# A change to a kernel

A Trainium2 kernel in Tile. Each change is traced through the code before it is run; then its result is given, and at the end why.

## The inputs

From the reference program:

~~~python
D_MODEL = 1024
BATCH = 1
SEQ = 512
DEPTH = 2
GRID_W = 64
CTX_LEN = 256
EPS = 1e-6
NA_HEADS = 8
NA_HEAD_DIM = 64
NA_WIDTH = NA_HEADS * NA_HEAD_DIM
NA_WIN_R = 8
NA_WIN_C = 16
NA_QBLOCK_C = 16
NA_KBAND_C = NA_QBLOCK_C + NA_WIN_C
POOL_WINDOWS = (2, 4, 8, 16)
POOL_GROUP = 128
POOL_WIDTH = POOL_GROUP * len(POOL_WINDOWS)
MLA_HEADS = 8
MLA_NOPE = 64
MLA_ROPE = 32
MLA_V = 64
MLA_Q_RANK = 512
MLA_KV_RANK = 256
MLA_QBLOCK = 128
ROPE_BASE = 10000.0
N_BRANCH = 3
BRANCH_W = 512
D_FF = 2816
CONV_W = 3
IN_SIZES = (NA_WIDTH, NA_WIDTH, NA_WIDTH, POOL_WIDTH, MLA_Q_RANK, MLA_KV_RANK, MLA_ROPE, N_BRANCH * D_MODEL)
IN_COLS = 3 * NA_WIDTH + POOL_WIDTH + MLA_Q_RANK + MLA_KV_RANK + MLA_ROPE + N_BRANCH * D_MODEL
kernel_name = 'hybrid_dit_na_pool_mla_block'
_drawn_inputs = setup_inputs
def setup_inputs(seed: int = 0) -> dict:
    key = jax.random.key(seed)
    ks = jax.random.split(key, 24)
    f32 = jnp.float32
    def nrm(k, shape, s):
        return jax.random.normal(k, shape, f32) * s
    def gain(k, n):
        return 1.0 + 0.05 * jax.random.normal(k, (DEPTH, n), f32)
    return {
        'x': nrm(ks[0], (BATCH, SEQ, D_MODEL), 1.0),
        'c': nrm(ks[1], (BATCH, D_MODEL), 1.0),
        'ctx': nrm(ks[2], (BATCH, CTX_LEN, D_MODEL), 1.0),
        'c_ctx': nrm(ks[3], (D_MODEL,), 1.0),
        'w_ada': nrm(ks[4], (DEPTH, D_MODEL, 6 * D_MODEL), 0.5 * D_MODEL ** -0.5),
        'b_ada': nrm(ks[5], (DEPTH, 6 * D_MODEL), 0.02),
        'norm_pre1': gain(ks[6], D_MODEL),
        'norm_post1': gain(ks[7], D_MODEL),
        'norm_pre2': gain(ks[8], D_MODEL),
        'norm_post2': gain(ks[9], D_MODEL),
        'w_in': nrm(ks[10], (DEPTH, D_MODEL, IN_COLS), D_MODEL ** -0.5),
        'na_rpb': nrm(ks[11], (DEPTH, NA_HEADS, 2 * NA_WIN_R - 1, 2 * NA_WIN_C - 1), 0.1),
        'pool_w': nrm(ks[12], (DEPTH, len(POOL_WINDOWS), POOL_GROUP, POOL_GROUP), POOL_GROUP ** -0.5),
        'pool_scale': 1.0 + 0.1 * jax.random.normal(ks[13], (DEPTH, POOL_WIDTH), f32),
        'mla_q_norm': gain(ks[14], MLA_Q_RANK),
        'w_uq': nrm(ks[15], (DEPTH, MLA_Q_RANK, MLA_HEADS * (MLA_NOPE + MLA_ROPE)), MLA_Q_RANK ** -0.5),
        'mla_kv_norm': gain(ks[16], MLA_KV_RANK),
        'w_ukv': nrm(ks[17], (DEPTH, MLA_KV_RANK, MLA_HEADS * (MLA_NOPE + MLA_V)), MLA_KV_RANK ** -0.5),
        'w_branch': nrm(ks[18], (DEPTH, N_BRANCH, BRANCH_W, D_MODEL), BRANCH_W ** -0.5),
        'w_o': nrm(ks[19], (DEPTH, D_MODEL, D_MODEL), D_MODEL ** -0.5),
        'w_up': nrm(ks[20], (DEPTH, D_MODEL, 2 * D_FF), D_MODEL ** -0.5),
        'conv_w': nrm(ks[21], (DEPTH, CONV_W, 2 * D_FF), CONV_W ** -0.5),
        'conv_b': nrm(ks[22], (DEPTH, 2 * D_FF), 0.02),
        'w_down': nrm(ks[23], (DEPTH, D_FF, D_MODEL), D_FF ** -0.5),
    }
def setup_inputs(seed=0):
    import zlib
    import numpy as np
    out = dict(_drawn_inputs(seed))
    spreads = {}
    factors = {'norm_post1': 2.743,
     'norm_post2': 2.789,
     'na_rpb': 8.0,
     'mla_q_norm': 8.0,
     'mla_kv_norm': 8.0,
     'conv_b': 5.55}
    for name, (base, spread) in spreads.items():
        noise = np.random.default_rng([zlib.crc32(name.encode()), seed]).standard_normal(out[name].shape)
        drawn = base * np.exp(spread * noise) if base else spread * noise
        out[name] = jnp.asarray(drawn.astype(out[name].dtype))
    for name, factor in factors.items():
        out[name] = (out[name] * factor).astype(out[name].dtype)
    return out
~~~

## The kernel

This version passes the check below. Parts that the changes do not touch are left out, as marked.

~~~python
import math
from contextlib import ExitStack
import concourse.bass as bass
import concourse.tile as tile
from concourse import mybir
from concourse.masks import make_identity
F32 = mybir.dt.float32
F32R = mybir.dt.float32r
AF = mybir.ActivationFunctionType
ALU = mybir.AluOpType
AX = mybir.AxisListType
PSUM = bass.MemoryType.PSUM
DRAM = bass.MemoryType.DRAM
D = 1024
KD = 8
SX = 512
SC = 256
NL = 2
EPS = 1e-6
FF = 2816
NFT = FF // 128
NEG = -1.0e30
HP = 100
BC = 704
PACE0, PACE1 = 12000.0, 6000.0
POOL_NORM = ()
# ... lines 27 to 33 stand in the diff
NWIN = 47
BIAS_OF_BLOCK = (0, 1, 1, 2)
BAND0 = (0, 8, 24, 32)
class Need:
    def __init__(self, reads=(), takes=(), at=0.0):
        self.reads, self.takes, self.at = reads, takes, at
class Sched:
    HOP = 230.0
    SLACK = 1500.0
    def __init__(self):
        self.t = 0.0
        self.ready, self.last, self.slots, self.slot_of = {}, {}, {}, {}
        self.busy = {}
        self.npool, self.by = 0, {}
        self.back, self.end = None, 0.0
    def pool(self, pool, bufs):
        return _Pool(self, pool, bufs)
    def took(self, key, bufs, name):
        sl = self.slots.setdefault(key, [])
        war = 0.0
        if len(sl) >= bufs:
            old = min(sl, key=lambda x: self.last.get(x, 0.0))
            sl.remove(old)
            war = self.last.get(old, 0.0)
        sl.append(name)
        self.ready[name] = self.last[name] = war
    def free_at(self, key, bufs):
        sl = self.slots.get(key, [])
        return 0.0 if len(sl) < bufs else min(self.last.get(x, 0.0) for x in sl) + self.HOP
    def put(self, eng, start, dur):
        q = self.busy.setdefault(eng, [])
        while len(q) > 40:
            q.pop(0)
        lo = q[0][0] if q else 0.0
        start = max(start, lo)
        for n, (a, b) in enumerate(q):
            if start + dur <= a:
                q.insert(n, (start, start + dur))
                return start + dur
            start = max(start, b)
        q.append((start, start + dur))
        return start + dur
    def op(self, eng, dur, outs, ins, late=0.0):
        t = 0.0
        for x in ins + outs:
            if x in self.ready:
                t = max(t, self.ready[x] + (120.0 if self.by.get(x) == eng else 200.0))
        e = self.end = self.put(eng, t, dur)
        for x in ins + outs:
            if x in self.ready:
                self.last[x] = max(self.last[x], e)
        for x in outs:
            if x in self.ready:
                self.ready[x], self.by[x] = e + late, eng
    def pe(self, dur, out, ins):
        for x in ins:
            if x in self.ready:
                self.t = max(self.t, self.ready[x] + self.HOP)
        if out in self.ready:
            self.t = max(self.t, self.ready[out])
        self.t += dur
        for x in ins + [out]:
            if x in self.ready:
                self.last[x] = max(self.last[x], self.t)
        if out in self.ready:
            self.ready[out], self.by[out] = self.t, "T"
    def when(self, w):
        t = w.at
        for x in w.reads:
            t = max(t, self.ready.get(x.name, 0.0) + self.HOP + self.SLACK)
        for p, tag, bufs in w.takes:
            t = max(t, p.free_at(tag, bufs))
        return t
    def step(self, u):
        w = next(u[3])
        u[2] = w if callable(w) or isinstance(w, Need) else self.t + w
    def run(self, gens):
        live = [[p, n, 0.0, g] for n, (p, g) in enumerate(gens)]
        while live:
            best = None
            for u in live + ([self.back] if self.back else []):
                w = u[2]
                if callable(w):
                    if not w():
                        continue
# ... lines 119 to 142 left out
class _Pool:
    def __init__(self, sch, pool, bufs):
        self.sch, self.pool, self.bufs = sch, pool, bufs
        sch.npool += 1
        self.id = sch.npool
    def tile(self, shape, dt, tag=None, bufs=None, name=None):
        kw = {} if bufs is None else {"bufs": bufs}
        t = self.pool.tile(shape, dt, tag=tag or name, name=name, **kw)
        self.sch.took((self.id, tag or name), bufs or self.bufs, t.name)
        return t
    def free_at(self, tag, bufs):
        return self.sch.free_at((self.id, tag), bufs or self.bufs)
class _Eng:
# ... lines 156 to 158 left out
    def __getattr__(self, op):
        f = getattr(self.eng, op)
        def call(*a, **kw):
            r = f(*a, **kw)
            outs, ins, n, psum, ptr = [], [], 0, False, 0
            for k, v in list(enumerate(a)) + list(kw.items()):
                if hasattr(v, "shape") and hasattr(v, "name"):
                    (outs if k in ("out", "accum_out", 0) else ins).append(v.name)
                    m = 1
                    for d in v.shape[1:]:
# ... lines 169 to 172 left out
            if self.key == "D":
                self.sch.op("D", 4.0 * n * kw["out"].shape[0] / DRATE, outs, ins, 2000.0)
# ... lines 175 to 185 left out
class _NC:
    def __init__(self, sch, nc):
        self.vector = _Eng(sch, "V", nc.vector)
        self.scalar = _Eng(sch, "A", nc.scalar)
        self.gpsimd = _Eng(sch, "P", nc.gpsimd)
        self.sync = _Eng(sch, "D", nc.sync)
        self.tensor = nc.tensor
def body(tc, I, out):
    sch = Sched()
    nc = _NC(sch, tc.nc)
    es = ExitStack()
    def mm(out, lhsT, rhs, start, stop):
        n = 1
        for d in rhs.shape[1:]:
            n *= d
        sch.pe(max(n, 256) * 0.4167 + 2.5 if rhs.dtype == F32R else max(n, 16) * 1.667, out.name, [lhsT.name, rhs.name])
        nc.tensor.matmul(out=out, lhsT=lhsT, rhs=rhs, start=start, stop=stop)
    def tr(out, in_):
        sch.pe(109, out.name, [in_.name])
        nc.tensor.transpose(out=out, in_=in_, identity=ident)
    const = es.enter_context(tc.tile_pool(name="const", bufs=1))
    dram = es.enter_context(tc.tile_pool(name="dram", bufs=1, space=DRAM))
    wp = sch.pool(es.enter_context(tc.tile_pool(name="wp", bufs=1)), 1)
    sm = es.enter_context(tc.tile_pool(name="sm", bufs=8))
    ad = es.enter_context(tc.tile_pool(name="ad", bufs=1))
    psum = {}
    pes = [ExitStack()]
    def psum_pools(name, nmm, n1):
        pes[0].close()
        pes[0] = ExitStack()
        psum["mm"] = sch.pool(pes[0].enter_context(tc.tile_pool(name="mm" + name, bufs=nmm, space=PSUM, reuse_waits="tile")), nmm)
        if n1:
            psum["p1"] = sch.pool(pes[0].enter_context(tc.tile_pool(name="p1" + name, bufs=n1, space=PSUM, reuse_waits="tile")), n1)
    class _P:
        def __init__(self, k):
            self.k = k
        def tile(self, *a, **kw):
            return psum[self.k].tile(*a, **kw)
        def free_at(self, tag, bufs):
            return psum[self.k].free_at(tag, bufs)
    pmm, ps1 = _P("mm"), _P("p1")
    MM, P1 = (pmm, "mm", None), (ps1, "p1", None)
    psum_pools("h", 3, 2)
    man = ExitStack()
    man.enter_context(tc.manual_schedule(engines={mybir.EngineType.PE}))
    ident = const.tile([128, 128], F32, name="ident")
    make_identity(tc.nc, ident)
    ones = const.tile([128, 128], F32, name="ones")
    nc.vector.memset(ones, 1.0)
    sel = const.tile([128, 4], F32, name="sel")
    nc.vector.memset(sel, 0.0)
    nc.vector.memset(sel[:, 0:1], 1.0)
    nc.vector.memset(sel[:, 3:4], 1.0)
    mhalf = const.tile([128, 8], F32, name="mhalf")
    nc.vector.memset(mhalf, -0.5)
    rope_c = const.tile([128, 768], F32, name="rope_c")
    xs = [dram.tile([SX, D], F32, name=f"xs{i}") for i in range(3)]
    cs = [dram.tile([SC, D], F32, name=f"cs{i}") for i in range(2)]
    moda = [dram.tile([2, 6 * D], F32, name=f"moda{i}") for i in range(NL)]
    accd = [dram.tile([8, 128, 768], F32, name=f"accd{i}") for i in range(NL)]
    gated = [dram.tile([8, 128, 768], F32, name=f"gated{i}") for i in range(NL)]
    cnt = {"lo": 0}
    def split(src, n, hi, lo, eng=None, scale=None):
        if scale is not None:
            nc.scalar.activation(out=hi, in_=src, func=AF.Copy, scale=scale)
            nc.vector.scalar_tensor_tensor(out=lo, in0=src, scalar=scale, in1=hi.bitcast(F32),
                                           op0=ALU.mult, op1=ALU.subtract)
            return
        nc.scalar.copy(out=hi, in_=src)
        cnt["lo"] += 1
        e = eng or (nc.gpsimd if cnt["lo"] % 3 == 0 else nc.vector)
        e.tensor_sub(out=lo, in0=src, in1=hi.bitcast(F32))
    class W:
        def __init__(self, src, shape, scale=None):
            self.src, self.shape, self.scale = src, shape, scale
            self.raw = self.w = None
            self.n = 1
            for s_ in shape:
                self.n *= s_
        def dma(self):
# ... lines 266 to 277 stand in the diff
                else:
                    r = lambda t: t[:, :n].rearrange("p (a k c) -> p a k c", a=self.shape[0], k=self.shape[1])
                self.w, self.whi, self.wlo = (r(hi), r(lo)), hi, lo
            return self.w
    def dense(tasks):
        ws = []
        for w, _ in tasks:
            if w is not None and w not in ws:
                ws.append(w)
        pos = {id(w): n for n, w in enumerate(ws)}
        def ahead(n):
            for m in range(n, min(n + 2, len(ws))):
                ws[m].dma()
            if n < len(ws):
                ws[n].prep()
        ahead(0)
        seen = set()
        for w, g in tasks:
            if w is not None:
                w.prep()
                if id(w) not in seen:
                    seen.add(id(w))
                    ahead(pos[id(w)] + 1)
                yield Need([w.whi, w.wlo], [MM])
            yield from g(w.w if w is not None else None)
    def parts(T):
        return [(0, SX), (SX, T)] if T > SX else [(0, T)]
    def mm3(ps, w, mov, nk, T):
        (wh, wl), (mh, ml) = w, mov
        n = 0
        for k in range(nk):
            for ww, mv in ((wh, ml), (wh, mh), (wl, mh)):
                for a, b in parts(T):
                    mm(out=ps[:, a:b], lhsT=ww[:, k, :], rhs=mv[:, k, a:b], start=n == 0, stop=n == 3 * nk - 1)
                n += 1
            if k < nk - 1:
                yield 0
    def evac(ps, hi, lo, scale=None):
        if scale is None:
            nc.scalar.copy(out=hi, in_=ps)
            nc.vector.tensor_sub(out=lo, in0=ps, in1=hi.bitcast(F32))
        else:
            nc.scalar.activation(out=hi, in_=ps, func=AF.Copy if isinstance(scale, float) else AF.Identity, scale=scale)
            nc.vector.scalar_tensor_tensor(out=lo, in0=ps, scalar=scale, in1=hi.bitcast(F32),
                                           op0=ALU.mult, op1=ALU.subtract)
    def rstd_of(ss, ss2=None):
        r = sm.tile([128, 1], F32, tag="rstd", name="rstd")
        nc.gpsimd.tensor_scalar(out=r, in0=ss, scalar1=1.0 if ss2 is None else ss2, scalar2=D * EPS,
                                op0=ALU.mult if ss2 is None else ALU.add, op1=ALU.add)
        nc.gpsimd.tensor_tensor(out=r, in0=r, in1=mhalf[:, 0:1], op=ALU.pow)
        return r
    st = const.tile([128, 8, 2], F32, name="st")
    tch = sm.tile([128, 16], F32, tag="tch", bufs=2, name="tch")
    cin = sm.tile([128, 16], F32, tag="cin", bufs=1, name="cin")
    nc.sync.dma_start(out=cin, in_=I["c2"])
    nc.scalar.activation(out=tch, in_=cin, func=AF.Tanh, scale=0.5)
    nc.vector.scalar_tensor_tensor(out=tch, in0=tch, scalar=1.0, in1=cin, op0=ALU.add, op1=ALU.mult)
    nc.vector.tensor_scalar_mul(out=st.rearrange("p k s -> p (k s)"), in0=tch, scalar1=0.5)
    def ada_end(l, ch, ps, ns):
        sec, half = ch // 2, ch % 2
        gain = {1: "norm_pre1", 2: "norm_post1", 4: "norm_pre2", 5: "norm_post2"}.get(sec)
        cols = slice(ch * 512, (ch + 1) * 512)
        bt = ad.tile([2, 512], F32, tag="adab", bufs=1, name="adab")
        nc.sync.dma_start(out=bt, in_=I["b_ada2"][l, :, cols])
        rt = ad.tile([2, 512], F32, tag="adar", bufs=1, name="adar")
        nc.vector.tensor_add(out=rt, in0=ps[0:2, :], in1=bt)
        if gain is not None:
            gt = ad.tile([2, 512], F32, tag="adag", bufs=1, name="adag")
            nc.sync.dma_start(out=gt, in_=I[gain][l, :, half * 512:(half + 1) * 512])
            nc.gpsimd.tensor_scalar(out=gt, in0=gt, scalar1=32.0, scalar2=None, op0=ALU.mult)
            add = 1.0 if sec in (1, 4) else 0.0
            nc.vector.scalar_tensor_tensor(out=rt, in0=rt, scalar=add, in1=gt, op0=ALU.add, op1=ALU.mult)
        nc.sync.dma_start(out=moda[l][0:ns, cols], in_=rt[0:ns])
    def ada_raw(l, ch, q):
        raw = wp.tile([128, 1024], F32, tag="raw", bufs=3, name="rawa")
        nc.sync.dma_start(out=raw, in_=I["w_ada"][l, ch, q])
        return raw
    def ada_back(items, pace):
        for l, ch, ns in items:
            accs = [ad.tile([128, 512], F32, tag="adacc", bufs=2, name="adacc") for _ in range(ns)]
            for q in range(4):
                raw = ada_raw(l, ch, q)
                yield Need([raw])
                for k in (2 * q, 2 * q + 1):
                    w = raw[:, (k % 2) * 512:(k % 2 + 1) * 512]
                    for s in range(ns):
                        sc = st[:, k, s:s + 1]
# ... lines 365 to 372 left out
            for s in range(ns):
                mm(out=ps[0:2, :], lhsT=sel[:, 2 * s:2 * s + 2], rhs=accs[s], start=s == 0, stop=s == ns - 1)
# ... lines 375 to 391 left out
            ps = ps1.tile([128, 512], F32, tag="p1", name="hps")
            for k in range(4):
                tr(ps[:, k * 128:(k + 1) * 128], t[:, (4 * g + k) * 128:(4 * g + k + 1) * 128])
            pv = ps.rearrange("p (k c) -> p k c", k=4)
            evac(pv, hhi[:, 4 * g:4 * g + 4, tt * 128:(tt + 1) * 128], hlo[:, 4 * g:4 * g + 4, tt * 128:(tt + 1) * 128])
    def softmax_tail(P, n, s):
        r = sm.tile([128, 1], F32, tag="rs", name="rs")
        nc.vector.reciprocal(out=r, in_=s)
        nc.vector.tensor_scalar_mul(out=P[:, :n], in0=P[:, :n], scalar1=r)
    def transpose_n(P, n):
        ps = ps1.tile([128, 512], F32, tag="p1", name="tps")
        for i in range(n):
            tr(ps[:, i * 128:(i + 1) * 128], P[:, i * 128:(i + 1) * 128])
        return ps
    def first2(w0, w1, mov, T, dst):
        ws = (w0.prep(), w1.prep())
        for _ in ws:
            dst.append(pmm.tile([128, 1024], F32, tag="mm", name="f2ps"))
        bounds = [(a, a + 256) for a in range(0, T, 256)]
        n = [0, 0]
        for a, b in bounds:
            tts = range(a // 128, b // 128)
            yield lambda: all(t in tokens for t in tts)
            yield Need(at=max(tokens[t] for t in tts) + sch.HOP)
            for q in range(2):
                (wh, wl), (mh, ml) = ws[q], mov
                c = 0
                for k in range(8):
                    for ww, mv in ((wh, ml), (wh, mh), (wl, mh)):
                        mm(out=dst[q][:, a:b], lhsT=ww[:, k, :], rhs=mv[:, k, a:b], start=c == 0, stop=c == 23)
                        c += 1
                yield 0
    tokens = {}
    def token_chain(g, tt):
        yield from g
        tokens[tt] = sch.end
    SIDES = ("left", "right")
    hes = ExitStack()
    hp = hes.enter_context(tc.tile_pool(name="hp0", bufs=1, side="left", reuse_waits="tile"))
    hhi = hp.tile([128, KD, 768], F32R, tag="hhi", name="hhi")
    hlo = hp.tile([128, KD, 768], F32R, tag="hlo", name="hlo")
    f2 = []
    with tc.tile_pool(name="pre0", bufs=1, side="right", reuse_waits="tile") as pre:
        pre = sch.pool(pre, 1)
        sel34 = pre.tile([34, 2], F32, name="sel34")
        nc.vector.memset(sel34, 0.0)
        nc.vector.tensor_copy(out=sel34[0:2], in_=ident[0:2, 0:2])
        nc.vector.tensor_copy(out=sel34[32:34], in_=ident[32:34, 32:34])
        st34 = pre.tile([128, 8, 34], F32R, name="st34")
        nc.gpsimd.memset(st34.bitcast(F32), 0.0)
        nc.vector.tensor_copy(out=st34[:, :, 0:2], in_=st)
        nc.vector.tensor_sub(out=st34[:, :, 32:34], in0=st, in1=st34[:, :, 0:2].bitcast(F32))
        adac = pre.tile([128, 3, 8], F32, name="adac")
        nc.sync.dma_start(out=adac, in_=I["ada_c"])
        nc.vector.tensor_scalar(out=adac[:, 0], in0=adac[:, 0], scalar1=32.0, scalar2=None, op0=ALU.mult)
        nc.vector.tensor_scalar(out=adac[:, 1], in0=adac[:, 1], scalar1=1.0, scalar2=None, op0=ALU.add)
        NRAW = 5
        xnt = pre.tile([128, KD, 768], F32, tag="xnt", name="xnt")
        raws, xin = {}, {}
        def raw_load(n):
            if n < 16:
                raws[n] = pre.tile([128, 1024], F32, tag="raw0", bufs=NRAW, name="raw0")
                nc.sync.dma_start(out=raws[n], in_=I["w_ada0"][n // 2, n % 2])
        def x_load(i):
            xin[i] = pre.tile([128, D], F32, tag="xt", bufs=6, name="xt")
            src, r = (I["x"], i) if i < 4 else (I["ctx"], i - 4)
            nc.sync.dma_start(out=xin[i], in_=src[r * 128:(r + 1) * 128, :])
        w0 = [W(I["w_in"][0, W_U + 3 - n], (8, 128)) for n in range(2)]
        for f, n in START:
            (raw_load, x_load, lambda n: w0[n].dma())[f](n)
        ahl, evs, col = {}, {}, {}
        def x_prep(i):
            xt = xin[i]
            ss = sm.tile([128, 1], F32, tag="ss", name="ss")
            sq = pre.tile([128, D], F32, tag="sq", name="sq")
            nc.scalar.activation(out=sq, in_=xt, func=AF.Square, accum_out=ss)
            r = rstd_of(ss)
            nc.vector.tensor_scalar_mul(out=xt, in0=xt, scalar1=r)
        def x_turn(i):
# ... lines 471 to 481 stand in the diff
                ahl[n] = hi, lo
        def ada_mm(n):
            if n >= 16:
                return
            b, q = n // 2, n % 2
            if q == 0:
                evs[b] = [ps1.tile([128, 512], F32, tag="p1", name="adaps")]
# ... lines 489 to 508 stand in the diff
            for s in range(2):
                c = slice(0, SX) if s == 0 else slice(SX, 768)
                A, B = ab[:, s:s + 1], ab[:, 2 + s:3 + s]
                nc.scalar.activation(out=hhi[:, b, c], in_=xnt[:, b, c], func=AF.Identity, scale=A, bias=B)
                nc.vector.tensor_scalar(out=xnt[:, b, c], in0=xnt[:, b, c], scalar1=A, scalar2=B, op0=ALU.mult, op1=ALU.add)
                nc.vector.tensor_sub(out=hlo[:, b, c], in0=xnt[:, b, c], in1=hhi[:, b, c].bitcast(F32))
        def u_mm(b):
            if b == 0:
                f2.extend(pmm.tile([128, 1024], F32, tag="mm", name="f2ps") for _ in range(2))
            for c in (slice(0, SX), slice(SX, 768)):
                for q in range(2):
                    wh, wl = w0[q].prep()
                    for n, (ww, mv) in enumerate(((wh, hhi), (wl, hhi), (wh, hlo))):
                        mm(out=f2[q][:, c], lhsT=ww[:, b, :], rhs=mv[:, b, c], start=b + n == 0, stop=b + n == 9)
        ada_split(0)
# ... lines 524 to 556 stand in the diff
        last = l == NL - 1
        TA = 768
        TQ = SX if last else 768
        NTT = TQ // 128
        h = (hhi, hlo)
        sA, sB = SIDES if l == 0 else SIDES[::-1]
        def pool_(st_, name, side, bufs=1):
            return sch.pool(st_.enter_context(tc.tile_pool(name=f"{name}{l}", bufs=bufs, side=side, reuse_waits="tile")), bufs)
        def win(i, scale=None):
            return W(I["w_in"][l, i], (8, 128), scale)
        if l == 0:
            nc.sync.dma_start(out=rope_c, in_=I["rope_c"])
        gn = sm.tile([128, 10], F32, tag="gn", bufs=2, name="gn")
        nc.sync.dma_start(out=gn, in_=I["gains"][l])
        qn, kvn, pscale = gn[:, 0:4], gn[:, 4:6], gn[:, 6:10]
        nc.vector.tensor_scalar_mul(out=qn, in0=qn, scalar1=ATT_SCALE)
        def gate(w, tgt):
            ps = pmm.tile([128, 1024], F32, tag="mm", name="gps")
            yield from mm3(ps, w, h, 8, TQ)
            nc.scalar.activation(out=tgt, in_=ps[:, :TQ], func=AF.Tanh, scale=0.5)
        def branch(w, o, tg):
            ps = pmm.tile([128, 1024], F32, tag="mm", name="mps")
            yield from mm3(ps, w, o, 4, TQ)
            return nc.vector.scalar_tensor_tensor(out=tg, in0=tg, scalar=1.0, in1=ps[:, :TQ], op0=ALU.add, op1=ALU.mult)
        OFF = ((16, 0, SX), (16 + SX + 16, SX, SC))
        NP = 16 + SX + 16 + (SC + 16 if not last else 0)
        strs = OFF[:1] if last else OFF
        pbe = ExitStack()
        pb = pool_(pbe, "pb", sB)
        ophi = pb.tile([128, 4, TQ], F32R, tag="ophi", name="ophi")
        oplo = pb.tile([128, 4, TQ], F32R, tag="oplo", name="oplo")
        pool_d = {}
        def pool_u(g, ps=None):
            def run(w):
                p = ps
                if p is None:
                    p = pmm.tile([128, 1024], F32, tag="mm", name="ups")
                    yield from mm3(p, w, h, 8, TQ)
                eng = nc.vector if g > 1 else nc.gpsimd
                u = pb.tile([128, 816], F32, tag="u", bufs=2, name="u")
                eng.memset(u[:, :NP], 0.0)
                for o, t0, n in strs:
                    nc.scalar.copy(out=u[:, o:o + n], in_=p[:, t0:t0 + n])
                s = u
                for step in range(g + 1):
                    s2 = pb.tile([128, 816], F32, tag="s", bufs=2, name="s")
                    eng.memset(s2[:, 0:8], 0.0)
                    eng.memset(s2[:, NP - 8:NP], 0.0)
                    if step == 0:
                        eng.tensor_add(out=s2[:, 8:NP - 8], in0=s[:, 7:NP - 9], in1=s[:, 8:NP - 8])
                    else:
                        q = 1 << (step - 1)
                        eng.tensor_add(out=s2[:, 8:NP - 8], in0=s[:, 8 - q:NP - 8 - q], in1=s[:, 8 + q:NP - 8 + q])
                    s = s2
                ic = pb.tile([128, 768], F32, tag="ic", bufs=2, name="ic")
                nc.sync.dma_start(out=ic, in_=I["icnt"][g:g + 1, :].to_broadcast([128, 768]))
                dd = pb.tile([128, 768], F32, tag="dd", bufs=2, name="dd")
                for o, t0, n in strs:
                    nc.vector.tensor_mul(out=dd[:, t0:t0 + n], in0=s[:, o:o + n], in1=ic[:, t0:t0 + n])
                    nc.vector.tensor_sub(out=dd[:, t0:t0 + n], in0=dd[:, t0:t0 + n], in1=u[:, o:o + n])
                dh = pb.tile([128, 1, TQ], F32R, tag="dh", bufs=4, name="dh")
                dl = pb.tile([128, 1, TQ], F32R, tag="dl", bufs=4, name="dl")
                split(dd[:, :TQ], TQ, dh[:, 0], dl[:, 0], nc.vector)
                pwr = pb.tile([128, 128], F32, tag="pwr", bufs=4, name="pwr")
                nc.sync.dma_start(out=pwr, in_=I["pool_w"][l, g])
                pwh = pb.tile([128, 1, 128], F32R, tag="pwh", bufs=4, name="pwh")
                pwl = pb.tile([128, 1, 128], F32R, tag="pwl", bufs=4, name="pwl")
                split(pwr, 128, pwh[:, 0], pwl[:, 0], nc.vector)
                pool_d[g] = (pwh, pwl), (dh, dl)
            return run
        def pool_mix(g):
            def run(_):
                ps = pmm.tile([128, 1024], F32, tag="mm", name="pwps")
                yield from mm3(ps, *pool_d[g], 1, TQ)
                evac(ps[:, :TQ], ophi[:, g], oplo[:, g], pscale[:, g:g + 1])
            return run
        def blk(t):
            return t.rearrange("p (b r c) -> p b r c", b=8, r=8)
        def rowm(t):
            return t.rearrange("p (r b c) -> p b r c", b=8, r=8)
        def evac_na(ps, hi, lo, T):
            evac(rowm(ps[:, :SX]), blk(hi[:, :SX]), blk(lo[:, :SX]))
            if T > SX:
                evac(ps[:, SX:T], hi[:, SX:T], lo[:, SX:T])
        qkvt = {}
        def na_proj(p, which):
            def run(w):
                T = TQ if which == "q" else TA
                ps = pmm.tile([128, 1024], F32, tag="mm", name=which + "ps")
                yield from mm3(ps, w, h, 8, T)
                if which != "v":
                    hi = na.tile([128, 768], F32R, tag="qkv", bufs=10, name=which + "h")
                    lo = na.tile([128, 768], F32R, tag="qkv", bufs=10, name=which + "l")
                    evac_na(ps, hi, lo, T)
                    qkvt[p, which] = (hi, lo)
                    return
                v = na.tile([128, 768], F32, tag="qkv", bufs=10, name="v")
                nc.scalar.copy(out=blk(v[:, :SX]), in_=rowm(ps[:, :SX]))
                nc.scalar.copy(out=v[:, SX:], in_=ps[:, SX:TA])
                qkvt[p, "v"] = v
            return run
        def na_vt(p):
            def run(_):
# ... lines 660 to 663 left out
                for i0 in range(0, 10, 4):
# ... lines 665 to 668 left out
                    nc.scalar.copy(out=vt[:, i0:i0 + n, :], in_=tp[:, :n * 128].rearrange("p (k c) -> p k c", k=n))
# ... lines 670 to 674 left out
        def na_unit(p, e, j):
# ... lines 676 to 678 left out
            rows = slice(64 * e, 64 * e + 64)
# ... lines 680 to 687 left out
            for c0 in (0, 256):
                k0 = 8 * BAND0[j] if c0 == 0 else SX
                for n, (a, b) in enumerate(((0, 1), (0, 0), (1, 0))):
                    mm(out=S[:, c0:c0 + 256], lhsT=(qh, ql)[a][rows, 128 * j:128 * j + 128],
                       rhs=(kh, kl)[b][rows, k0:k0 + 256], start=n == 0, stop=n == 2)
# ... lines 693 to 708 left out
            nc.scalar.copy(out=PT, in_=tp)
            yield Need([PT])
            for i in range(4):
                iv = 2 * j + i if i < 2 else 6 + i
                mm(out=ops[rows, j * 128:(j + 1) * 128], lhsT=vt[:, iv, rows], rhs=PT[:, i * 128:(i + 1) * 128],
# ... lines 714 to 718 left out
        def na_ctx_unit(p, e):
# ... lines 720 to 722 left out
            rows = slice(64 * e, 64 * e + 64)
            S = ps1.tile([128, 512], F32, tag="p1", name="Sc")
            for qt in range(2):
                for n, (a, b) in enumerate(((0, 1), (0, 0), (1, 0))):
                    mm(out=S[:, qt * 256:(qt + 1) * 256], lhsT=(qh, ql)[a][rows, SX + qt * 128:SX + (qt + 1) * 128],
                       rhs=(kh, kl)[b][rows, SX:768], start=n == 0, stop=n == 2)
# ... lines 729 to 742 left out
            nc.scalar.copy(out=PT, in_=tp)
            yield Need([PT], [P1])
            opc = ps1.tile([128, 512], F32, tag="p1", name="opc")
            for qt in range(2):
                for i in range(2):
                    mm(out=opc[rows, qt * 128:(qt + 1) * 128], lhsT=vt[:, 8 + i, rows],
                       rhs=PT[:, (2 * qt + i) * 128:(2 * qt + i + 1) * 128], start=i == 0, stop=i == 1)
            evac(opc[rows, 0:256], nahi[rows, p, SX:768], nalo[rows, p, SX:768])
# ... lines 751 to 814 left out
        for p in range(4):
            us = [(e, j) for e in range(2) for j in range(4)] + ([] if last else [("c", 0), ("c", 1)])
            for e, j in us:
                units.append((p, (lambda p=p, j=j: na_ctx_unit(p, j)) if e == "c" else (lambda p=p, e=e, j=j: na_unit(p, e, j))))
        def stream():
            while units:
                p = units[0][0]
                if p not in ready:
                    yield lambda p=p: p in ready
                    continue
# ... lines 825 to 844 left out
        def kr_task(w):
            ps = pmm.tile([128, 1024], F32, tag="mm", name="krps")
# ... lines 847 to 853 left out
        def c_task(key, i, T):
            def run(w):
                ps = pmm.tile([128, 1024], F32, tag="mm", name="cps")
# ... lines 857 to 868 left out
        def c_norm1(key, nt, T):
            def run(_):
# ... lines 871 to 873 left out
                for i in range(nb):
                    mm(out=ps[:, i:i + 1], lhsT=tot[:, i * 128:(i + 1) * 128], rhs=ones[:, 0:1], start=True, stop=True)
# ... lines 876 to 880 left out
                for i in range(nb):
                    rb = cr.tile([128, 128], F32, tag="rb", bufs=6, name="rb")
                    nc.gpsimd.tensor_scalar(out=rb, in0=ones, scalar1=rc[:, i:i + 1], scalar2=None, op0=ALU.mult)
                    cst[key, "rb"].append(rb)
                yield 0
            return run
        def c_norm2(key, nt, T, gg, dh, dl):
            def run(_):
                nb = T // 128
                yield Need(cst[key, "rb"], [MM])
                rs = pmm.tile([128, 1024], F32, tag="mm", name="rsps")
                for i in range(nb):
                    mm(out=rs[:, i * 128:(i + 1) * 128], lhsT=cst[key, "rb"][i], rhs=ident, start=True, stop=True)
# ... lines 894 to 927 left out
        for e, ro in ((0, 64), (1, 32)):
            kk = krt[ro:ro + 32]
            nc.scalar.copy(out=Kt[e][0][ro:ro + 32], in_=kk)
            nc.vector.tensor_sub(out=Kt[e][1][ro:ro + 32], in0=kk, in1=Kt[e][0][ro:ro + 32].bitcast(F32))
        ml = pool_(mes, "ml", sB, 2)
        V = ml.tile([128, 6, 8, 128], F32R, tag="V", bufs=1, name="V")
        def v_task(w):
            wvh, wvl = w
            for tt in range(6):
                ps = ps1.tile([128, 512], F32, tag="p1", name="vps")
                n = 0
                for k in range(2):
                    for a, b in ((ckh, wvl), (ckh, wvh), (ckl, wvh)):
                        mm(out=ps, lhsT=a[:, k, tt * 128:(tt + 1) * 128], rhs=b[:, k, :], start=n == 0, stop=n == 5)
# ... lines 942 to 947 left out
        def piece(wk, mov, nk, a, b, res):
            yield Need((), [P1])
            ps = ps1.tile([128, 512], F32, tag="p1", name="pps")
            res.append(ps[:, :b - a])
            n = 0
            for k in range(nk):
                for ww, mv in ((0, 1), (0, 0), (1, 0)):
                    mm(out=res[-1], lhsT=wk[ww][:, k, :], rhs=mov[mv][:, k, a:b], start=n == 0, stop=n == 3 * nk - 1)
# ... lines 956 to 959 left out
        def rope_task(g):
            def run(w):
                rh = ml.tile([128, TQ], F32R, tag="rh", bufs=1, name="rh")
                rl = ml.tile([128, TQ], F32R, tag="rl", bufs=1, name="rl")
                for a, b in parts(TQ):
                    ts = []
                    for q, tab in enumerate((rope_c, rope_s)):
# ... lines 967 to 970 left out
                        ts.append(t[:, :b - a])
                    nc.gpsimd.tensor_add(out=ts[0], in0=ts[0], in1=ts[1])
                    nc.scalar.copy(out=rh[:, a:b], in_=ts[0])
# ... lines 974 to 976 left out
        def pair_task(p):
            def run(w):
                for key, mov, nk, k0, T in (("k", (ckh, ckl), 2, 4, TA), ("q", (cqh, cql), 4, 0, TQ)):
                    hi = ml.tile([128, T], F32R, tag=key + "h", bufs=1, name=key + "h")
                    lo = ml.tile([128, T], F32R, tag=key + "l", bufs=1, name=key + "l")
                    for a, b in parts(T):
                        r = []
                        yield from piece((w[0][:, k0:], w[1][:, k0:]), mov, nk, a, b, r)
                        evac(r[0], hi[:, a:b], lo[:, a:b])
                    staged[key] = (hi, lo)
# ... lines 987 to 1006 left out
        def scores(hd, qp, q2):
            e = hd % 2
            kr0, kr1 = KR[e]
            S = pmm.tile([128, 1024], F32, tag="mm", name="S")
            mx = sm.tile([128, 6], F32, tag="mx", name="mxm")
            P = ml.tile([128, 768], F32, tag="P", bufs=NP_, name="P")
            if q2 is not None:
                qs = slice(qp * 256 + q2 * 128, qp * 256 + (q2 + 1) * 128)
                for n, (a, b) in enumerate(((0, 1), (0, 0), (1, 0))):
                    for c0, c1 in ((0, SX), (SX, 768)):
                        mm(out=S[:, c0:c1], lhsT=Qt[e][a][kr0:kr1, qs], rhs=Kt[e][b][kr0:kr1, c0:c1], start=n == 0, stop=n == 2)
# ... lines 1018 to 1020 left out
            else:
                for z in range(2):
                    for n, (a, b) in enumerate(((0, 1), (0, 0), (1, 0))):
                        mm(out=S[:, z * 256:(z + 1) * 256], lhsT=Qt[e][a][kr0:kr1, SX + z * 128:SX + (z + 1) * 128],
# ... lines 1025 to 1044 left out
        def apply(hd, qp):
# ... lines 1046 to 1071 left out
            for i in range(nkt):
                for t in (pth, ptl):
                    mm(out=po[:, 0:256], lhsT=V[:, k0 + i, hd, :], rhs=t[:, i, :], start=n == 0, stop=n == 2 * nkt - 1)
                    n += 1
            o1 = ml.tile([128, 256], F32, tag="o1", bufs=1, name="o1")
            nc.scalar.copy(out=o1[0:64], in_=po[64:128, 0:256])
# ... lines 1078 to 1104 left out
        mhi = mt.tile([128, KD, 768], F32R, tag="mhi", name="mhi")
        mlo = mt.tile([128, KD, 768], F32R, tag="mlo", name="mlo")
# ... lines 1107 to 1109 left out
        for p in range(4):
            nc.scalar.copy(out=omhi[:, p], in_=om[:, p])
# ... lines 1112 to 1127 left out
        with tc.tile_pool(name=f"mg{l}", bufs=2, side=sB, reuse_waits="tile") as mg_:
            mg_ = sch.pool(mg_, 2)
            def mla_merge(d):
                def m(w):
# ... lines 1132 to 1139 left out
                    late.append((d, ac))
# ... lines 1141 to 1155 left out
        with tc.tile_pool(name=f"wo{l}", bufs=1, side=sA, reuse_waits="tile") as wo:
# ... lines 1157 to 1171 left out
            def wo_task():
                G = [load_mod(l, 2, s, wo, f"m2{s}") for s in range(NTT // 4 + (NTT % 4 > 0))]
                for hf in range(2):
# ... lines 1175 to 1179 left out
                    for tt in range(NTT):
                        ps = pmm.tile([128, 1024], F32, tag="mm", name="yps")
                        n = 0
                        for k in range(8):
                            for a, b in ((mhi, ws[k][1]), (mhi, ws[k][0]), (mlo, ws[k][0])):
                                mm(out=ps[:, 0:512], lhsT=a[:, k, tt * 128:(tt + 1) * 128], rhs=b,
# ... lines 1186 to 1211 left out
        def up_task(n):
            def run(w):
                if n < 2:
                    ps = f2[n]
                else:
                    ps = pmm.tile([128, 1024], F32, tag="mm", name="ffps")
# ... lines 1218 to 1237 left out
                for hf in range(2):
# ... lines 1239 to 1243 left out
                    wd.append((wh, wl))
                gts[it] = (gh, gl, wd)
            return run
        def down(tt, its, first):
            ps = pmm.tile([128, 1024], F32, tag="mm", name="dps")
            for hf in range(2):
                n = 0
                for it in its:
                    gh, gl, wd = gts[it]
                    for a, b in ((gh, wd[hf][1]), (gh, wd[hf][0]), (gl, wd[hf][0])):
                        mm(out=ps[:, hf * 512:(hf + 1) * 512], lhsT=a[:, tt * 128:(tt + 1) * 128], rhs=b,
# ... lines 1255 to 1257 left out
            if first:
                nc.scalar.copy(out=y[:, tt], in_=ps)
# ... lines 1260 to 1269 left out
        for gi, gs in enumerate(groups):
            its = list(range(it, it + gs))
            tasks += up[2 * it:2 * it + 2]
            if pend is not None:
                tasks.append((None, down_task(pend, pend[0] == 0)))
# ... lines 1275 to 1283 left out
        with tc.tile_pool(name=f"po{l}", bufs=1, side=sA, reuse_waits="tile") as po_:
# ... lines 1285 to 1288 left out
            def end_down():
                parts3 = {}
                def half(tt, hf, its):
                    if (tt, hf) not in parts3:
                        parts3[tt, hf] = pmm.tile([128, 1024], F32, tag="mm", name="dps")
                    ps = parts3[tt, hf]
                    for it in its:
                        gh, gl, wd = gts[it]
                        for n, (a, b) in enumerate(((gh, wd[hf][1]), (gh, wd[hf][0]), (gl, wd[hf][0]))):
                            mm(out=ps[:, 0:512], lhsT=a[:, tt * 128:(tt + 1) * 128], rhs=b,
# ... lines 1299 to 1347 left out
def _arrays(i):
# ... lines 1349 to 1370 left out
    rows = np.broadcast_to(r8, (8, 8))
    qr = np.concatenate([rows.ravel()] * 2)[:, None]
    kr_ = np.concatenate([rows.ravel()] * 4)[None, :]
# ... lines 1374 to 1377 left out
    for j in (0, 1, 3):
# ... lines 1379 to 1384 left out
        rp.append(padded[:, :, rr, rc].reshape(2, 8, 128, 256))
# ... lines 1386 to 1404 left out
    ab = lambda t: np.stack([t[..., :FF].reshape(t.shape[:-1] + (NFT, 128)), t[..., FF:].reshape(t.shape[:-1] + (NFT, 128))], -2)
    wu = ab(f["w_up"]).reshape(2, 8, 128, 44, 128)
    a["w_up"] = c(wu.transpose(0, 3, 2, 1, 4).reshape(2, 44, 128, 1024))
    cw = np.concatenate([f["conv_w"], f["conv_b"][:, None, :]], 1)
    a["conv"] = c(ab(cw).reshape(2, 4, 44, 128).transpose(0, 3, 2, 1))
# ... lines 1410 to 1421 left out
    for win in (2, 4, 8, 16):
        r = []
        for L in (SX, SC):
            tt = np.arange(L)
            r.append(1.0 / (np.clip(tt + win // 2, 0, L) - np.clip(tt - win // 2, 0, L)))
        ic.append(np.concatenate(r))
    a["icnt"] = c(np.stack(ic).astype(np.float32))
    return a
def kernel(**inputs):
# ... lines 1431 to 1435 left out
    for name, a in _arrays(inputs).items():
        arrays[f"in_{name}"] = a
        I[name] = nc.dram_tensor(f"in_{name}", a.shape, mybir.dt.from_np(a.dtype), kind="ExternalInput").ap()
# ... lines 1439 to 1443 left out
~~~

## The check

Each version is built for the chip and then run in the instruction-level simulator with its race detector on. The run must end, and the outputs must be finite and agree with the reference within bounds. A version can fail by a data race, a semaphore race, a deadlock, NaN or inf, wrong values, a read of memory that it has not written, or a refusal by the build. The simulator fills memory that was never written with NaN and refuses most reads of bytes that still belong to an earlier tile. Tile gives a tile its slot at its first write; tiles of one tag take their slots in the order in which the code first writes them, while other ready work may be reordered; a deadlock over slots is found when the kernel is built. The race detector takes semaphore waits and drains, with what follows from them, as order. Queue order serves between TensorE's matmuls and transposes, except in the row-tile case below; on another engine it does not order a compute instruction's write after an earlier compute instruction's read, whatever the distance. It also counts as data races, when nothing orders them, two engines on one PSUM bank and 32-partition quadrant, reads included; two matmuls from different row tiles of one tiling mode into one bank and quadrant; and two Pool instructions in which different Q7 cores both read or both write the same 16 partitions, the cores being counted from each operand's start partition. A wait on an engine's compute instruction covers its earlier compute instructions. Most reads of SBUF or PSUM bytes last written under another tensor's name are refused, padding included.

## Change 1, to the kernel above

~~~diff
--- before.py
+++ after.py
@@ -27,7 +27,8 @@
 KGAP = 800.0
 T_PRI, S_PRI, K_PRI = 2, 0, 1
 DRATE = 360.0
-APOOL = (1, 5, 9, 13)
+APOOL = (7, 9, 11, 13)
+NF, XDVE = 2, (1, 3, 5)
 START = [(0, 0), (1, 0), (0, 1), (1, 1), (1, 2), (1, 3), (1, 4), (1, 5), (0, 2), (2, 0), (0, 3), (2, 1), (0, 4)]
 ATT_SCALE = 96 ** -0.5
 W_Q, W_K, W_V, W_U, W_CQ, W_CKV, W_KR, W_G = 0, 4, 8, 12, 16, 20, 22, 23
@@ -266,12 +267,12 @@
             if self.raw is None:
                 self.raw = wp.tile([128, 1024], F32, tag="raw", bufs=3, name="raw")
                 nc.sync.dma_start(out=self.raw[:, :self.n], in_=self.src)
-        def prep(self):
+        def prep(self, pool=wp):
             if self.w is None:
                 self.dma()
                 n = self.n
-                hi = wp.tile([128, 1024], F32R, tag="whl", bufs=4, name="whi")
-                lo = wp.tile([128, 1024], F32R, tag="whl", bufs=4, name="wlo")
+                hi = pool.tile([128, 1024], F32R, tag="whl", bufs=4, name="whi")
+                lo = pool.tile([128, 1024], F32R, tag="whl", bufs=4, name="wlo")
                 split(self.raw[:, :n], n, hi[:, :n], lo[:, :n], scale=self.scale)
                 if len(self.shape) == 2:
                     r = lambda t: t[:, :n].rearrange("p (k c) -> p k c", k=self.shape[0])
@@ -471,11 +472,12 @@
             ps = pmm.tile([128, 1024], F32, tag="mm", name="xps")
             for k in range(KD):
                 tr(ps[:, k * 128:(k + 1) * 128], xin[i][:, k * 128:(k + 1) * 128])
-            nc.scalar.copy(out=xnt[:, :, i * 128:(i + 1) * 128], in_=ps.rearrange("p (k c) -> p k c", k=KD))
+            (nc.vector.tensor_copy if i in XDVE else nc.scalar.copy)(out=xnt[:, :, i * 128:(i + 1) * 128],
+                                                                     in_=ps.rearrange("p (k c) -> p k c", k=KD))
         def ada_split(n):
-            if n < 16:
-                hi = pre.tile([128, 1024], F32R, tag="ahl", bufs=8, name="ahi")
-                lo = pre.tile([128, 1024], F32R, tag="ahl", bufs=8, name="alo")
+            if 2 * NF <= n < 16:
+                hi = pre.tile([128, 1024], F32R, tag="ahl", bufs=6, name="ahi")
+                lo = pre.tile([128, 1024], F32R, tag="ahl", bufs=6, name="alo")
                 nc.scalar.copy(out=hi, in_=raws[n])
                 (nc.gpsimd if n in APOOL else nc.vector).tensor_sub(out=lo, in0=raws[n], in1=hi.bitcast(F32))
                 raw_load(n + NRAW)
@@ -489,20 +491,26 @@
             ps = evs[b][0]
             for kk in range(4):
                 k = 4 * q + kk
+                if b < NF:
+                    mm(out=ps[0:2, 0:256], lhsT=st[:, k, :], rhs=raws[n][:, kk * 256:(kk + 1) * 256], start=k == 0, stop=k == 7)
+                    continue
                 for x, w in enumerate(ahl[n]):
                     mm(out=ps[0:34, 0:256], lhsT=st34[:, k, :], rhs=w[:, kk * 256:(kk + 1) * 256],
                        start=k + x == 0, stop=k + x == 8)
+            if b < NF:
+                raw_load(n + NRAW)
             if q:
+                rows = 2 if b < NF else 34
                 ev = pre.tile([34, 256], F32, tag="ev", bufs=2, name="ev")
-                nc.vector.tensor_copy(out=ev, in_=ps[0:34, 0:256])
-                evs[b].append(ev)
+                nc.vector.tensor_copy(out=ev[0:rows], in_=ps[0:rows, 0:256])
+                evs[b].append(ev[0:rows])
         def column(b):
             if b >= KD:
                 return
             ps, ev = evs[b]
             for z in range(2):
-                mm(out=ps[:, 256 + 2 * z:258 + 2 * z], lhsT=ev[:, z * 128:(z + 1) * 128], rhs=sel34, start=True, stop=True)
-            ab = pre.tile([128, 4], F32, tag="ab", bufs=3, name="ab")
+                mm(out=ps[:, 256 + 2 * z:258 + 2 * z], lhsT=ev[:, z * 128:(z + 1) * 128], rhs=sel34[0:ev.shape[0]], start=True, stop=True)
+            ab = pre.tile([128, 4], F32, tag="ab", bufs=4, name="ab")
             nc.vector.tensor_scalar(out=ab[:, 0:2], in0=ps[:, 256:258], scalar1=adac[:, 1, b:b + 1],
                                     scalar2=adac[:, 0, b:b + 1], op0=ALU.add, op1=ALU.mult)
             nc.vector.tensor_scalar(out=ab[:, 2:4], in0=ps[:, 258:260], scalar1=adac[:, 2, b:b + 1], scalar2=None, op0=ALU.add)
@@ -524,33 +532,34 @@
         x_prep(0)
         ada_split(1)
         x_prep(1)
+        ada_mm(0)
         x_turn(0)
-        ada_mm(0)
         x_prep(2)
+        ada_mm(1)
         x_turn(1)
         x_prep(3)
-        ada_mm(1)
+        x_prep(4)
         x_turn(2)
+        x_turn(3)
+        column(0)
         ada_split(2)
-        x_prep(4)
-        x_turn(3)
-        ada_split(3)
         x_prep(5)
+        ada_mm(2)
         x_turn(4)
         x_turn(5)
-        column(0)
-        w0[0].prep()
-        ada_mm(2)
-        w0[1].prep()
+        ada_split(3)
+        ada_mm(3)
+        w0[0].prep(pre)
         ada_split(4)
-        ada_mm(3)
+        w0[1].prep(pre)
         ada_split(5)
+        column(1)
         for b in range(KD):
             ada_mm(2 * b + 4)
             ada_mm(2 * b + 5)
-            column(b + 1)
             ada_split(2 * b + 6)
             ada_split(2 * b + 7)
+            column(b + 2)
             u_mm(b)
     sch.background(ada_back([(0, ch, 2) for ch in range(4, 12)], PACE0))
     for l in range(NL):
~~~

### Trace

1. The diff, hunk by hunk.
- Constants: `APOOL` becomes (7, 9, 11, 13); `NF, XDVE = 2, (1, 3, 5)` are new.
- `prep(self, pool=wp)`: the `whl` tiles may come from another pool.
- `x_turn`: odd i evacuates `xnt` on VectorE instead of ScalarE. `ada_split` acts only for 4 <= n < 16; tag `ahl` goes from 8 to 6 slots.
- `ada_mm`: for b < 2, plain fp32 matmuls of `st` with `raws[n]` into `ps[0:2, 0:256]`, and `raw_load(n + NRAW)` is issued there. `ev` is written on 2 or 34 rows. `column` slices `sel34`; `ab` goes from 3 to 4 slots.
- Call order: `ada_mm`, `x_prep`, `x_turn`, `column`, `ada_split` and `w0[..].prep(pre)` are rearranged; the loop runs `column(b + 2)`.

2. Names. `NF` and `XDVE` are module constants used inside functions. `pool=wp` is evaluated when class `W` is defined, and `wp` is made before it. `pre` has been rebound to a `_Pool`, whose `tile(shape, dt, tag, bufs, name)` accepts the call. In `ada_split` the ScalarE copy still writes `hi` whole before `tensor_sub` reads it, on GpSimd for n in `APOOL`; all operands are SBUF, so that is legal.

3. Do raw tiles arrive for every n? `START` loads 0 to 4, which fills five slots. `ada_mm(0..3)` loads 5, 6, 7, 8; `ada_split(4)` loads 9, `ada_split(5)` loads 10, and the loop reaches 15 at `ada_split(10)`. The code order of first writes is 5, 6, 7, 8, 9, 10, and each takes a slot whose reader stands earlier: raw 5 follows the matmuls of `ada_mm(0)`, and raw 9 follows the split of raw 4. No cycle appears.

4. Are the `ahl` slots enough? Splits 4 and 5 take four of the six and split 6 takes the last two. Split 7 needs those of 4, whose readers are in `ada_mm(4)`, issued at the top of trip b=0. At b=1, `ada_mm(6)` and `ada_mm(7)` read `ahl` 6 and 7 before splits 8 and 9 are issued. At b=5, `ada_mm(14)` and `ada_mm(15)` read 14 and 15, and `ada_split(16)` does nothing. Six slots suffice.

5. The fp32 matmul. For b=0, n=0 gives k=0..3 and n=1 gives k=4..7, with start at k=0 and stop at k=7. The stationary operand is [128, 2], the moving one [128, 256], both SBUF and F32, and the output is 2 partitions of one bank. `ev[0:2]` is copied by VectorE and `evs[b].append(ev[0:rows])` keeps only those rows. In `column`, `lhsT` is [2, 128] and `sel34[0:2]` is the 2x2 identity copied from `ident`; contraction sizes agree. The column matmul's `first_mm` clears bits of the bank only after `ev` has been taken, and it writes columns 256 to 259, so no partial sum is lost.

6. PSUM slots. `p1` has two. `evs[0]` is taken at `ada_mm(0)`, `evs[1]` at `ada_mm(2)`, `evs[2]` at `ada_mm(4)`; `column(0)` and `column(1)` both stand before that last one. At b=1, `evs[3]` takes the slot released by `column(1)`. In the last working trip, b=5, `evs[7]` is finished and `column(7)` follows. `mm` has three slots for six `xps` tiles, then two `f2ps`; every earlier reader precedes.

7. Column coverage for `u_mm`. `column(0)` and `column(1)` come before the loop, and `column(2)` to `column(7)` in trips 0 to 5. `u_mm(b)` therefore finds `hhi[:, b]` and `hlo[:, b]` issued earlier. That leaves the question of what each `column` itself reads.

8. `column(b)` goes on past the hunk, with `for s in range(2):` and `c = slice(0, SX) if s == 0 else slice(SX, 768)`, and reads `xnt[:, b, c]` in `nc.scalar.activation(out=hhi[:, b, c], in_=xnt[:, b, c], ...)` and in the in-place `tensor_scalar`. So `column(0)` needs `xnt[:, 0, 0:768]`. Who writes it? `x_turn(i)` writes `xnt[:, :, i * 128:(i + 1) * 128]`, so all of i=0..5 are needed. The new order reads:
`x_turn(0)`, `x_turn(1)`, `x_turn(2)`, `x_turn(3)`, `column(0)`, `ada_split(2)`, `x_prep(5)`, `ada_mm(2)`, `x_turn(4)`, `x_turn(5)`.
At `column(0)`, columns 0 to 511 are written. Columns 512 to 767 are not: their writers `x_turn(4)` and `x_turn(5)` are later in the code. The old order had `column(0)` after `x_turn(5)`.

9. Could the scheduler repair that? Dependencies follow the traced order: the read at s=1 comes before the write, so it becomes a write-after-read edge, and `x_turn(4)` is made to wait for `column(0)`. The read never receives the context tokens. Nothing printed fills `xnt` beforehand: `pre.tile(... name="xnt")` is followed by no memset. Of the s=1 readers, the activation is the first in code, over 256 unwritten elements on every partition. Were that read let through, `hhi[:, 0, 512:768]` and `hlo` there would hold NaN, and `u_mm(0)` would carry it into `f2`. The in-place result in `xnt` is also overwritten later by `x_turn(4)`.

10. Other columns. `column(1)` follows `x_turn(5)`, so its reads are covered. Only b=0 at s=1 is at fault.

11. Space, in bytes per partition, from printed tiles. `pre`: 8 + 1088 + 96 + 24576 (`xnt`) + 20480 (`raw0`) + 24576 (`xt`) + 4096 + 24576 (`ahl`) + 2048 + 64 + 16384 (`whl`) = 117992. `hp` 49152, `wp` 28672, `const` 4208, `ad` 10240, `sm` about 560. The sum is about 210824, against the roughly 208 KiB (212992) that the Trainium skill's "SBUF — State Buffer" gives as usable. It fits by about 2 KiB, so a refusal for space remains possible only through padding or tiles in left-out lines.

12. The VectorE evacuation: `tensor_copy` takes one PSUM input, writes SBUF, and follows the transposes by data dependence; it is legal.

13. Weighing. The read in step 8 happens on every schedule, since the issue order puts the reader ahead of its writers. The first fault forecast is a read of `xnt[:, 0, 512:768]` that was never written. The tight space is only a lesser possibility.

Verdict before the run: it reads memory that it has not written, or goes out of bounds (chance of passing: 3 in 100).

### Result

The version read memory that it had not written, or went out of bounds.

~~~text
RuntimeError: Attempt to read data for sbuf tensor xnt_129 (id: 19) accessed memory that's uninitialized
~~~

## Trying a fix

Step 8 found it: the message's `xnt_129` is the `xnt` tile, read for columns 512 to 767 by `column(0)` ahead of `x_turn(4)` and `x_turn(5)`. The repair is to place `column(0)` after `x_turn(5)`. No other `column` call has the slip.

~~~diff
--- before.py
+++ after.py
@@ -542,5 +542,4 @@
         x_turn(2)
         x_turn(3)
-        column(0)
         ada_split(2)
         x_prep(5)
@@ -548,4 +547,5 @@
         x_turn(4)
         x_turn(5)
+        column(0)
         ada_split(3)
         ada_mm(3)
~~~

All six writers of `xnt` now precede `column(0)`. Its `p1` tile `evs[0]` is held longer, but `evs[1]` takes the second slot and `evs[2]` comes only at `ada_mm(4)`, after both columns; two `ev` slots still suffice. The simulator had already started, so the tight space did not stop the build. A race or wrong value later in the run, hidden by the early stop, is the remaining risk, and a small one. Chance of passing: 89 in 100.

The patched version passed the check.

The pass confirms that `column(0)` after `x_turn(5)` suffices; the patched version was not run on a chip. It cures the fault and gives up only the change's early `column(0)`: its matmuls and `ab` work no longer stand before `x_turn(4)`. Raising `x_prep(5)`, `x_turn(4)` and `x_turn(5)` above `column(0)` would be another mend. The slot counts held, though no run tested any hunk alone.

## Why change 1 failed

Tile takes dependences from the code's order, so a read must follow its writers there; the code and the message bear this out. Before the change, `column(0)` stood after every `x_turn` call, which protected the modulation at `s == 1`. A chip would be harmed too (not run): `hhi` and `hlo` for block 0 would be built from stale bytes in the context columns.

The trace in hindsight. Steps 8 and 9 decided it, by the real cause. Step 9 has one false clause: the in-place result "is also overwritten later by `x_turn(4)`". `x_turn(4)` covers only columns 512 to 639, and `x_turn(5)` covers 640 to 767. The recounted space sum of 210824 bytes holds. Step 11 left open padding and left-out lines; the failing version already reached the simulator, and the patched version adds no tile, so the space doubt is settled. The slot counts, the fp32 `ada_mm` path and `prep(pre)`, which the patch leaves alone, meet the check as parts of the whole.

To carry over. When a reordering moves a call ahead of others that fill one tile by column blocks, list every column range the moved call reads and find the writer of each before it in code order.
